# A change to a kernel

A Trainium2 kernel in raw Bass for eight cores. Each change is traced through the code before it is run; then its result is given, and at the end why.

## The inputs

From the reference program:

~~~python
D_MODEL = 1024
BATCH = 8
SEQ = 2048
DEPTH = 1
CHUNK = 128
A_GROUPS = 8
A_GROUP_DIM = D_MODEL // A_GROUPS
A_WIDTH = A_GROUPS * A_GROUP_DIM
B_HEADS = 16
B_HEAD_DIM = D_MODEL // B_HEADS
B_WIDTH = B_HEADS * B_HEAD_DIM
DILATED_PATTERNS = ((128, 1), (512, 4), (2048, 16))
N_BRANCHES = 2
D_FF = 4 * D_MODEL
EPS = 1e-6
IN_SPLITS = (A_WIDTH, 2 * A_WIDTH, 2 * A_WIDTH + B_WIDTH, 2 * A_WIDTH + 2 * B_WIDTH,
             2 * A_WIDTH + 3 * B_WIDTH, 2 * A_WIDTH + 3 * B_WIDTH + D_MODEL)
IN_COLS = 2 * A_WIDTH + 3 * B_WIDTH + N_BRANCHES * D_MODEL
kernel_name = "hybrid_gmlp_dilated_alibi_block"
def setup_inputs(seed: int = 0) -> dict:
    key = jax.random.key(seed)
    ks = jax.random.split(key, 20)
    f32 = jnp.float32
    def nrm(k, shape, scale):
        return jax.random.normal(k, shape, f32) * scale
    def gain(k, n):
        return 1.0 + nrm(k, (DEPTH, n), 0.02)
    return {
        "x": nrm(ks[0], (BATCH, SEQ, D_MODEL), 1.0),
        "norm_mix_pre": gain(ks[1], D_MODEL),
        "w_in": nrm(ks[2], (DEPTH, D_MODEL, IN_COLS), D_MODEL ** -0.5),
        "b_gate": nrm(ks[3], (DEPTH, N_BRANCHES, D_MODEL), 0.02),
        "ln_v_g": gain(ks[4], A_WIDTH),
        "ln_v_b": nrm(ks[5], (DEPTH, A_WIDTH), 0.02),
        "w_s": nrm(ks[6], (DEPTH, A_GROUPS, CHUNK, CHUNK), 0.5 * CHUNK ** -0.5),
        "b_s": 1.0 + nrm(ks[7], (DEPTH, A_GROUPS, CHUNK), 0.02),
        "w_a_proj": nrm(ks[8], (DEPTH, A_WIDTH, D_MODEL), A_WIDTH ** -0.5),
        "w_b_proj": nrm(ks[9], (DEPTH, B_WIDTH, D_MODEL), B_WIDTH ** -0.5),
        "w_out": nrm(ks[10], (DEPTH, D_MODEL, D_MODEL), D_MODEL ** -0.5),
        "norm_mix_post": gain(ks[11], D_MODEL),
        "norm_ffn_pre": gain(ks[12], D_MODEL),
        "w_ff1": nrm(ks[13], (DEPTH, D_MODEL, D_FF), D_MODEL ** -0.5),
        "w_ff2": nrm(ks[14], (DEPTH, D_FF, D_MODEL), D_FF ** -0.5),
        "norm_ffn_post": gain(ks[15], D_MODEL),
    }
~~~

## The kernel

This version passes the check below. Parts that the changes do not touch are left out, as marked.

~~~python
import math
from contextlib import ExitStack
import numpy as np
import ml_dtypes
import concourse.bass as bass
import concourse.mybir as mybir
from concourse.bass_utils import run_bass_kernel_spmd
F32 = mybir.dt.float32
BF16 = mybir.dt.bfloat16
AF = mybir.ActivationFunctionType
ALU = mybir.AluOpType
EPS = 1e-6
SEQ = 2048
DM = 1024
NCORES = 8
class Sched:
    ENGS = ("pe", "act", "dve", "pool", "sp")
    def __init__(self, nc):
        self.nc = nc
        self.es = ExitStack()
        self.lists = {e: [] for e in self.ENGS}
        self.sem = {e: self.es.enter_context(nc.semaphore("s_" + e)) for e in self.ENGS}
        self.cnt = {e: 0 for e in self.ENGS}
        self.waited = {e: {} for e in self.ENGS}
        self.lastw = {}
        self.readers = {}
        self.dma_sems = {}
        self.dma_cnt = {}
    def _need(self, eng, dep):
        key, sem, val = dep
        if key == eng and eng == "pe":
            return
        w = self.waited[eng]
        if w.get(key, 0) >= val:
            return
        w[key] = val
        self.lists[eng].append(("wait", sem, val))
    def _deps(self, eng, reads, writes):
        for b in list(reads) + list(writes):
            d = self.lastw.get(b)
            if d is not None:
                self._need(eng, d)
        for b in writes:
            for d in self.readers.get(b, ()):
                self._need(eng, d)
    def _mark(self, tok, reads, writes):
        for b in writes:
            self.lastw[b] = tok
            self.readers[b] = []
        for b in reads:
            self.readers.setdefault(b, []).append(tok)
    def op(self, eng, fn, reads=(), writes=(), signal=True):
        self._deps(eng, reads, writes)
        if signal:
            self.cnt[eng] += 1
            self.lists[eng].append(("op", fn, self.sem[eng], 1))
            tok = (eng, self.sem[eng], self.cnt[eng])
        else:
            self.lists[eng].append(("op", fn, None, 0))
            tok = (eng, self.sem[eng], self.cnt[eng] + 1)
        self._mark(tok, reads, writes)
    def dma(self, queue, fn, chan, reads=(), writes=()):
        if chan not in self.dma_sems:
            self.dma_sems[chan] = self.es.enter_context(self.nc.semaphore("d_" + str(chan)))
            self.dma_cnt[chan] = 0
        self._deps(queue, reads, writes)
        self.dma_cnt[chan] += 16
        sem = self.dma_sems[chan]
        self.lists[queue].append(("op", fn, sem, 16))
        tok = ("dma_" + str(chan), sem, self.dma_cnt[chan])
        self._mark(tok, reads, writes)
    def alias(self, new, olds):
        for nk in new:
            toks = self.readers.setdefault(nk, [])
            for o in olds:
                d = self.lastw.get(o)
                if d is not None:
                    toks.append(d)
                toks += self.readers.get(o, [])
    def barrier(self):
        toks = [(e, self.sem[e], self.cnt[e]) for e in ("pe", "act", "dve", "pool") if self.cnt[e] > 0]
        toks += [("dma_" + str(c), self.dma_sems[c], self.dma_cnt[c]) for c in self.dma_sems]
        for e in self.ENGS:
            for t in toks:
                if t[0] != e:
                    self._need(e, t)
                elif e != "pe":
                    self._need(e, t)
# ... lines 89 to 91 left out
        def replay(lst, e):
            for it in lst:
                if it[0] == "wait":
                    e.wait_ge(it[1], it[2])
                else:
                    ins = it[1](e)
                    if it[2] is not None:
                        ins.then_inc(it[2], it[3])
        with nc.Block() as block:
            @block.tensor
            def _(e):
                replay(lists["pe"], e)
            @block.scalar
            def _(e):
                replay(lists["act"], e)
            @block.vector
            def _(e):
                replay(lists["dve"], e)
            @block.gpsimd
            def _(e):
                replay(lists["pool"], e)
            @block.sync
            def _(e):
                replay(lists["sp"], e)
        self.es.close()
class Arena:
    def __init__(self, nc, off):
        self.nc = nc
        self.off = off
    def get(self, name, shape, dt):
        size = (2 if dt == BF16 else 4) * math.prod(shape[1:])
        off = (self.off + 31) // 32 * 32
        self.off = off + size
        return self.nc.alloc_sbuf_tensor_at("sb_" + name, list(shape), dt, offset=off)
def blkk(T, rows, p, blk):
    if p == 0:
        return T[rows, 128 * blk:128 * blk + 128]
    if p == 1:
        s = 512 * (blk % 4) + blk // 4
        return T[rows, s:s + 509:4]
    return T[rows, blk:SEQ:16]
def blkq(T, rows, p, blk, n=1):
    if p == 0:
        return T[rows, 128 * blk:128 * blk + 128 * n]
    if p == 1:
        c, b = blk // 4, blk % 4
        return T[rows, :].rearrange("p (b m c i) -> p b m c i", b=16, m=4, c=4)[:, 4 * b:4 * b + 4 * n, :, c, :]
    return T[rows, :].rearrange("p (b r i) -> p b r i", b=16, r=16)[:, :, blk, :]
def build_nc():
    nc = bass.Bass("TRN2", target_bir_lowering=False)
    def din(name, shape, dt=F32):
        return nc.dram_tensor(name, list(shape), dt, kind="ExternalInput").ap()
# ... lines 144 to 163 left out
    out_d = nc.dram_tensor("out", [SEQ, DM], F32, kind="ExternalOutput").ap()
    w1s_d = nc.dram_tensor("w1_bf", [8, 128, 4096], BF16).ap()
    w2s_d = nc.dram_tensor("w2_bf", [8, 128, 4096], BF16).ap()
    vs_d = nc.dram_tensor("v_tok", [2, SEQ, 192], BF16).ap()
    S = Sched(nc)
    top = ExitStack()
    psP = [top.enter_context(nc.psum_tensor(n, [128, 1024], F32)) for n in ("psa", "pss0", "pss1", "psc")]
    ps = [psP[k // 2][:, 512 * (k % 2):512 * (k % 2) + 512] for k in range(8)]
    PK = [f"ps{k}" for k in range(8)]
# ... lines 173 to 194 left out
    VT = ar.get("VT", [128, SEQ], BF16)
    EBh = [ar.get(f"EBh{i}", [128, 10, 128], BF16) for i in range(2)]
    NET, NPT, LAG = 3, 5, 2
    Et = [ar.get(f"Et{i}", [128, 1024], BF16) for i in range(NET)]
    o_pt = ar.off
    PT = [ar.get(f"PT{i}", [128, 1024], BF16) for i in range(NPT)]
# ... lines 201 to 217 left out
    NGV = 6
# ... lines 219 to 223 left out
    BS = ara.get("BS", [128, 8, 128], F32)
# ... lines 225 to 227 left out
    R = at("R", o_acc, [128, 8, 128], F32)
    def mm(out, lhsT, rhs, start, stop, reads, writes, signal):
        S.op("pe", lambda e: e.matmul(out, lhsT=lhsT, rhs=rhs, start=start, stop=stop, skip_group_check=True),
             reads=reads, writes=writes, signal=signal)
    def rsq(col, eps, keys):
        S.op("act", lambda e: e.activation(out=col, in_=col, func=AF.Ln, scale=1.0, bias=eps), reads=[], writes=keys)
        S.op("act", lambda e: e.activation(out=col, in_=col, func=AF.Exp, scale=-0.5), reads=[], writes=keys)
    def load(queue, dst, src, key, reads=(), after=()):
        S._deps(queue, after, ())
        S.dma(queue, lambda e: e.dma_start(out=dst, in_=src), key, reads=reads, writes=[key])
    conv = [(w1s_d[i], w1_d[i], f"w1s{i}") for i in range(8)] + [(w2s_d[i], w2_d[i], f"w2s{i}") for i in range(8)]
    HT = [f"hT{i}" for i in range(16)]
    def wload(hp, after=(), js=(1, 0, 2)):
        d = hp % 2
        for j in js:
            load("pool", wqkv[d][:, j, :, :].rearrange("p k c -> p (k c)"), wqkv_d[8 * j + hp], f"wqkv{d}{j}", after=after)
# ... lines 244 to 246 left out
    VA = [V0[i] + V1[i] + [f"vaug{i}_2"] for i in range(2)]
    for i in range(2):
        S.op("pool", lambda e, i=i: e.memset(vaug[i][:, 0:16, 64:128], 1.0), reads=[], writes=V0[i])
    def p1_sq(i):
        b = i % 8
        load("sp", xt[b][:], x_d[128 * i:128 * i + 128, :], f"xt{b}")
        if i == 0:
            load("sp", gbc[:], gains_d[0:1, :].partition_broadcast(128), "gbc")
        S.op("act", lambda e: e.activation(out=junk[:], in_=xt[b][:], func=AF.Square, scale=1.0 / 32, accum_out=rstd[:, i:i + 1]),
             reads=[f"xt{b}"], writes=["junk", f"rstd{i}"])
    def p1_nrm(tiles):
        rsq(rstd[:, tiles[0]:tiles[-1] + 1], EPS, [f"rstd{i}" for i in tiles])
        for i in tiles:
            b = i % 8
            S.op("dve", lambda e, i=i, b=b: e.scalar_tensor_tensor(out=xn[b][:], in0=xt[b][:], scalar=rstd[:, i:i + 1],
                                                                   in1=gbc[:], op0=ALU.mult, op1=ALU.mult),
                 reads=[f"xt{b}", f"rstd{i}", "gbc"], writes=[f"xn{b}"])
    def p1_tr(i):
        b = i % 8
        pk = 2 + i % 4
        pbf = ps[pk].bitcast(BF16)
        for kc in range(8):
            S.op("pe", lambda e, kc=kc: e.transpose(out=pbf[:, kc * 128:(kc + 1) * 128],
                                                    in_=xn[b][:, kc * 128:(kc + 1) * 128], identity=ident[:]),
                 reads=[f"xn{b}", "ident"], writes=[PK[pk]], signal=(kc == 7))
        o = hT[:, i // 4, :, 128 * (i % 4):128 * (i % 4) + 128]
        S.op("dve", lambda e: e.tensor_copy(out=o, in_=pbf.rearrange("p (k t) -> p k t", k=8)),
             reads=[], writes=[PK[pk], f"hT{i}"])
# ... lines 275 to 277 left out
    def fbank():
        pk = min((0, 1, 6, 7) if head[0] else (0, 1), key=lambda b: used[b])
        pctr[0] += 1
        used[pk] = pctr[0]
        return pk
# ... lines 283 to 300 left out
        def copy():
            S.op("act", lambda e: e.activation(**args), reads=[], writes=[PK[pk], key])
# ... lines 303 to 324 left out
    def vout(hp, w):
        d = hp % 2
        S.dma("sp", lambda e: e.dma_start(out=vs_d[d, 512 * w:512 * w + 512, :].rearrange("(b p) c -> p b c", p=128),
                                          in_=vaug[d][:, 4 * w:4 * w + 4, :]), f"vw{d}{w}",
              reads=[V0[d][w]], writes=[f"vs{d}{w}"])
    def vin1(hp, w):
        d = hp % 2
        S.dma("sp", lambda e: e.dma_start(out=vaug[d][:, 16 + 4 * w:20 + 4 * w, :],
                                          in_=vs_d[d, 512 * w:512 * w + 512, :].rearrange("(i c) e -> i c e", c=4)), f"vp{d}{w}",
              reads=[f"vs{d}{w}"], writes=[V1[d][w]])
    def vin2(hp):
        d = hp % 2
        S.dma("sp", lambda e: e.dma_start(out=vaug[d][:, 32:48, :], in_=vs_d[d].rearrange("(i r) e -> i r e", r=16)), f"vq{d}",
              reads=[f"vs{d}{w}" for w in range(4)], writes=[f"vaug{d}_2"])
    def vraw(n, hf):
        pk = fbank()
        for kc in range(8):
            mm(ps[pk], hT[:, n // 4, kc, 128 * (n % 4):128 * (n % 4) + 128], wv[:, kc, 512 * hf:512 * hf + 512],
               kc == 0, kc == 7, [f"hT{n}", f"wv{kc}"], [PK[pk]], kc == 7)
        S.op("act", lambda e: e.activation(out=vr[n][:, 512 * hf:512 * hf + 512], in_=ps[pk], func=AF.Copy),
             reads=[], writes=[PK[pk], f"vr{n}"])
# ... lines 346 to 348 left out
    def warm(n):
        for _ in range(n):
            mm(ps[7], ident[:], ident[:].unsqueeze(1).broadcast_to([128, 4, 128]), True, True, ["ident"], [PK[7]], False)
# ... lines 352 to 386 left out
    ACC = [f"{a}{h}_{n}" for a in ("acc", "ld") for h in range(2) for n in range(4)]
    DEN = [f"db{h}_{n}" for h in range(2) for n in range(4)]
# ... lines 389 to 394 left out
    def run_deferred(force=False):
        while deferred and (force or deferred[0][0] <= gs[0]):
            deferred.pop(0)[1]()
# ... lines 398 to 430 left out
    for hp in range(8):
# ... lines 432 to 449 left out
        def emit_s(k, hp=hp, d=d, jobs=jobs):
            J = jobs[k]
# ... lines 452 to 463 left out
            W = max(c + 128 * abs(nq) for _, nq, c in J["parts"])
# ... lines 465 to 475 left out
        def emit_m(k, d=d, jobs=jobs):
            J = jobs[k]
            p, W, e, ek, pt, ptk = J["p"], J["W"], Et[J["g_"] % NET], f"Et{J['g_'] % NET}", J["pt"], J["ptk"]
            v3 = lambda T: T[:].rearrange("p (h c) -> p h c", h=2)
            EB = EBh[d][:].rearrange("p (h e) q -> p h e q", h=2)
            rk = [ek, f"EBh{d}"]
            cur1 = EB[:, :, 2 * p, :]
            if p == 2 or (p == 1 and J["n"] == 0):
                for h in range(2):
                    S.op("dve", lambda en, h=h: en.tensor_tensor(
                        out=v3(pt)[:, h, :].rearrange("p (a q) -> p a q", q=128), in0=v3(e)[:, h, :].rearrange("p (a q) -> p a q", q=128),
                        in1=EB[:, h, 2 * p:2 * p + 1, :].broadcast_to([128, 4, 128]), op=ALU.mult), reads=rk, writes=[ptk])
            elif W == 512:
                for h in range(2):
                    eb2 = EB[:, h, 2 * p:2 * p + 2, :].rearrange("p a q -> p (a q)")
                    S.op("dve", lambda en, h=h, eb2=eb2: en.tensor_tensor(
                        out=v3(pt)[:, h, :].rearrange("p (a q) -> p a q", q=256), in0=v3(e)[:, h, :].rearrange("p (a q) -> p a q", q=256),
                        in1=eb2.unsqueeze(1).broadcast_to([128, 2, 256]), op=ALU.mult), reads=rk, writes=[ptk])
            else:
                S.op("dve", lambda en: en.tensor_tensor(
                    out=v3(pt)[:, :, 0:256].rearrange("p h (a q) -> p h a q", a=2), in0=v3(e)[:, :, 0:256].rearrange("p h (a q) -> p h a q", a=2),
                    in1=EB[:, :, 2 * p:2 * p + 2, :], op=ALU.mult), reads=rk, writes=[ptk])
                S.op("dve", lambda en: en.tensor_tensor(out=v3(pt)[:, :, 256:384], in0=v3(e)[:, :, 256:384], in1=cur1, op=ALU.mult),
                     reads=rk, writes=[ptk])
        def emit_pv(k, d=d, hp=hp, jobs=jobs):
            J = jobs[k]
# ... lines 502 to 504 left out
            for h in range(2):
                ac, ack = ps[6 + h], PK[6 + h]
                lw = lambda blk, h=h: vaug[d][:, blk, 64 * h:64 * h + 128]
                if first:
                    for r in range(16):
                        T = PT2[r // 4]
# ... lines 511 to 534 left out
            if last:
                def fin():
                    sl = slice(512 * n, 512 * n + 512)
                    S.op("act", lambda e: e.activation(out=denbc[:, sl], in_=denbc[:, sl], func=AF.Exp, scale=-1.0),
                         reads=[], writes=[f"db0_{n}", f"db1_{n}"])
                    S.op("dve", lambda e: e.tensor_tensor(out=ybT[:, n, hp, :], in0=acc[:, sl], in1=denbc[:, sl], op=ALU.mult),
                         reads=[f"acc{h}_{n}" for h in range(2)] + [f"db{h}_{n}" for h in range(2)], writes=[f"yb{hp}_{n}"])
                deferred.append((gs[0] + (12 if hp < 7 else 4), fin))
# ... lines 543 to 561 left out
    GC = lambda n: gcs[n // 8][:, n % 8, :]
# ... lines 563 to 565 left out
    PTK = [f"PT{i}" for i in range(NPT)] + [f"PTs{i}" for i in range(4)]
# ... lines 567 to 574 left out
    def vtile(n):
        pk = 2 * ((n - 4) % 3)
# ... lines 577 to 589 left out
        S.op("dve", lambda e: e.tensor_copy(out=rstdv[:, n:n + 1], in_=bst[:, 13:14]), reads=["bst"], writes=["rstdv"])
        S.op("dve", lambda e: e.tensor_scalar(out=nmean[:, n:n + 1], in0=bst[:, 12:13], scalar1=-1.0, scalar2=0.0, op0=ALU.mult, op1=ALU.add),
             reads=["bst"], writes=[f"nm{n}"])
    def vtile2(n):
        gvn, gk = gvof(n)
        if vpos[n] % 2:
            S.op("dve", lambda e: e.scalar_tensor_tensor(out=GC(n), in0=gvn[:], scalar=nmean[:, n:n + 1], in1=lgbc[:], op0=ALU.add, op1=ALU.mult),
                 reads=[gk + "h0", gk + "h1", f"nm{n}", "lgbc"], writes=[f"gc{n}"])
            return
        S.op("act", lambda e: e.activation(out=gvn[:], in_=gvn[:], func=AF.Identity, bias=nmean[:, n:n + 1]),
             reads=[f"nm{n}"], writes=[gk + "h0", gk + "h1"])
        S.op("pool", lambda e: e.tensor_tensor(out=GC(n), in0=gvn[:], in1=lgbc[:], op=ALU.mult), reads=[gk + "h0", gk + "h1", "lgbc"], writes=[f"gc{n}"])
    S.alias([f"gv{i}h{h}" for i in range(NGV) for h in range(2)], ["VT", "EBh0", "EBh1", "PT0"] + [f"Et{i}" for i in range(NET)])
    S.alias(["R"], ACC)
    run_deferred(True)
    S.op("pool", lambda e: e.tensor_tensor(out=wsTf[:], in0=wsTf[:], in1=maskt[:].unsqueeze(1).broadcast_to([128, 8, 128]),
                                           op=ALU.mult), reads=["wsTf", "maskt"], writes=["wsTf"])
    for i in range(17):
        if i and vorder[i - 1] < 4:
            j = vorder[i - 1]
            S.alias([f"gc{8 + 2 * j}", f"gc{9 + 2 * j}"], [f"vr{j}"])
        if i < 16:
            vtile(vorder[i])
        if i:
            vtile2(vorder[i - 1])
        if i % 4 == 1:
            dst, src, key = conv.pop(0)
            load("pool", dst, src, key, after=[f"gc{vorder[i - 1]}"])
    def mkR(hf):
        mm(ps[hf], onesf[:], wsTf[:, 4 * hf:4 * hf + 4, :].rearrange("p g t -> p (g t)"), True, True,
           ["onesf", "wsTf"], [PK[hf]], True)
        for gi in range(4):
            g = 4 * hf + gi
            S.op("dve", lambda e, g=g, gi=gi: e.scalar_tensor_tensor(
                out=R[:, g, :], in0=ps[hf][:, 128 * gi:128 * gi + 128], scalar=lb[:, g:g + 1], in1=BS[:, g, :],
                op0=ALU.mult, op1=ALU.add), reads=["lb", "BS"], writes=[PK[hf], "R"])
    assert not deferred
    for w in range(1, 4):
        S.alias([f"ya{c}_{w}" for c in range(8)], [f"gv{i}h{h}" for i in (2 * w - 2, 2 * w - 1) for h in range(2)])
    wg = [at(f"wg{i}", o_wv + 8192 * i, [128, 4, 8, 128], BF16) for i in range(2)]
    S.alias([f"wg{i}{j}" for i in range(2) for j in range(4)], [f"wv{k}" for k in range(8)])
    def wgload(cb):
        b = cb % 2
        srcs = [wg_d[cb], wg_d[8 + cb], wa_d[cb], wb_d[cb]]
        for j in (0, 1, 3, 2):
            load("pool", wg[b][:, j, :, :].rearrange("p k c -> p (k c)"), srcs[j], f"wg{b}{j}")
    def mkwsn(n):
        b = n % 2
        S.op("dve", lambda e: e.tensor_scalar(out=wsn[b][:], in0=wsTf[:], scalar1=rstdv[:, n:n + 1], scalar2=1.0,
                                              op0=ALU.mult, op1=ALU.mult),
             reads=["wsTf", "rstdv"], writes=[f"wsn{b}"])
    def gate_mm(n):
        b = n % 2
        for hf in range(2):
            pk = (2 * n + hf) % 4
            for gi in range(4):
                g = 4 * hf + gi
                mm(ps[pk][:, 128 * gi:128 * gi + 128], GC(n)[:, 128 * g:128 * g + 128], wsn[b][:, g, :], gi == 0, True,
                   [f"gc{n}", f"wsn{b}"], [PK[pk]], gi == 3)
    def gate_ev(n):
        for hf in range(2):
            pk = (2 * n + hf) % 4
            tb = (2 * n + hf) % 2
            S.op("dve", lambda e, hf=hf, pk=pk, tb=tb: e.tensor_tensor(
                out=tmpm[tb][:].rearrange("p a t -> p (a t)"), in0=ps[pk],
                in1=R[:, 4 * hf:4 * hf + 4, :].rearrange("p a t -> p (a t)"), op=ALU.add),
                reads=["R"], writes=[PK[pk], f"tmpm{tb}"])
            yv = yaT[:, n // 4, 4 * hf:4 * hf + 4, 128 * (n % 4):128 * (n % 4) + 128]
            S.op("pool", lambda e, yv=yv, tb=tb: e.tensor_tensor(out=yv, in0=yv, in1=tmpm[tb][:], op=ALU.mult),
                 reads=[f"tmpm{tb}"], writes=[f"ya{c}_{n // 4}" for c in range(4 * hf, 4 * hf + 4)])
    gsteps = []
    for w in range(4):
        for cb in range(8):
            pk = 4 + (cb + 2) % 4
            for kc in range(8):
                mm(ps[pk], wua[:, cb, kc, :], hT[:, w, kc, :], kc == 0, kc == 7,
                   [f"wua{cb}"] + HT[4 * w:4 * w + 4], [PK[pk]], kc == 7)
            S.op("act", lambda e, cb=cb, w=w, pk=pk: e.activation(out=yaT[:, w, cb, :], in_=ps[pk], func=AF.Gelu_apprx_tanh),
                 reads=[], writes=[PK[pk], f"ya{cb}_{w}"])
            if gsteps:
                gsteps.pop(0)()
            if w == 0 and cb in (1, 5):
                mkR(cb // 4)
            if cb == 3:
                dst, src, key = conv.pop(0)
                load("pool", dst, src, key, after=[f"ya{cb}_{w}"])
        if w == 0:
            rsq(rstdv, EPS, ["rstdv"])
            mkwsn(0)
            gsteps += [lambda: None] * 2
        for n in range(4 * w, 4 * w + 4):
            gsteps.append(lambda n=n: (gate_mm(n), mkwsn(n + 1) if n < 15 else None))
            gsteps.append(lambda n=n: gate_ev(n))
        if w == 0:
            wgload(0)
        if w == 1:
            wgload(1)
    merged = at("merged", base, [128, 4, 8, 512], BF16)
    S.alias([f"mg{w}" for w in range(4)], [f"wua{k}" for k in range(8)] + [f"gc{n}" for n in range(8, 16)])
    wout = at("wout", base + 32768, [128, 8, 1024], BF16)
    arc = Arena(nc, o_den)
    sg = [arc.get(f"sg{i}", [128, 512], F32) for i in range(2)]
    xo = [at("xo0", o_lg, [128, DM], F32), arc.get("xo1", [128, DM], F32)]
    xoq = []
    ard = Arena(nc, o_pt + 1024)
    gb3 = ard.get("gb3", [128, 3, DM], F32)
    junk3 = ard.get("junk3", [128, DM], BF16)
    assert ard.off <= o_den
    st3 = at("st3", o_wv + 16384, [128, 32], F32)
    S.alias(["sg0", "sg1", "xo1"], DEN)
    S.alias(["xo0"], ["lgbc"])
    S.op("dve", lambda e: e.tensor_scalar(out=bg[:], in0=bg[:], scalar1=0.5, scalar2=0.0, op0=ALU.mult, op1=ALU.add),
         reads=["bg"], writes=["bg"])
    S.op("dve", lambda e: e.tensor_scalar(out=bgn[:], in0=bg[:], scalar1=-2.0, scalar2=0.0, op0=ALU.mult, op1=ALU.add),
         reads=["bg"], writes=["bgn"])
    def cgroup(cb, w, po, tanh=True, hook=(), bk=(0, 1, 2, 3)):
        hook = list(hook)
        b = cb % 2
        acts = [hT, hT, yaT, ybT]
        rd = [HT[4 * w:4 * w + 4], HT[4 * w:4 * w + 4], [f"ya{c}_{w}" for c in range(8)], [f"yb{h}_{w}" for h in range(8)]]
        for j in (0, 1, 3, 2):
            pk = po + bk[j]
            for kc in range(8):
                mm(ps[pk], wg[b][:, j, kc, :], acts[j][:, w, kc, :], kc == 0, kc == 7, [f"wg{b}{j}"] + rd[j], [PK[pk]], kc == 7)
            if hook:
                hook.pop(0)()
            if j < 2 and tanh:
                S.op("act", lambda e, j=j, pk=pk: e.activation(out=sg[j][:], in_=ps[pk], func=AF.Tanh, scale=0.5,
                                                               bias=bg[:, 8 * j + cb:8 * j + cb + 1]),
                     reads=["bg"], writes=[PK[pk], f"sg{j}"])
            elif j < 2:
                S.op("act", lambda e, j=j, pk=pk: e.activation(out=sg[j][:], in_=ps[pk], func=AF.Exp, scale=-1.0,
                                                               bias=bgn[:, 8 * j + cb:8 * j + cb + 1]),
                     reads=["bgn"], writes=[PK[pk], f"sg{j}"])
                S.op("act", lambda e, j=j: e.activation(out=sg[j][:], in_=sg[j][:], func=AF.Ln, scale=1.0, bias=1.0),
                     reads=[], writes=[f"sg{j}"])
                S.op("act", lambda e, j=j: e.activation(out=sg[j][:], in_=sg[j][:], func=AF.Exp, scale=-1.0),
                     reads=[], writes=[f"sg{j}"])
            else:
                o, g, gk, ok = (sg[1], sg[1], "sg1", "sg1") if j == 3 else (sg[0], sg[0], "sg0", "sg0")
                S.op("dve", lambda e, pk=pk, o=o, g=g: e.scalar_tensor_tensor(out=o[:], in0=g[:], scalar=1.0 if tanh else 2.0, in1=ps[pk],
                                                                              op0=ALU.add if tanh else ALU.mult, op1=ALU.mult),
                     reads=[gk], writes=[PK[pk], ok])
        S.op("dve", lambda e: e.tensor_tensor(out=merged[:, w, cb, :], in0=sg[0][:], in1=sg[1][:], op=ALU.add),
             reads=["sg0", "sg1"], writes=[f"mg{w}"])
    hid = hT[:].rearrange("p w k t -> p (w k) t")
    x1s = [at("x1a", o_acc, [128, 4, DM], F32), at("x1b", o_wv, [128, 4, DM], F32)]
    xn3 = [at(f"xn3{i}", o_yb + 2048 * i, [128, DM], BF16) for i in range(4)]
    h2T = at("h2T", base + 49152, [128, 8, 512], BF16)
    w1b = [at("w1b0", o_yb + 8192, [128, 8, 512], BF16), at("w1b1", base + 49152 + 8192, [128, 8, 512], BF16)]
    w2b = [at(f"w2b{i}", o_yb + 16384 + 8192 * i, [128, 8, 512], BF16) for i in range(2)]
    fsb = at("fsb", base + 49152 + 16384, [128, 4, DM], F32)
    xoctr = [0]
    def sqr(src, col, reads, writes):
        S.op("act", lambda e: e.activation(out=junk3[:, 0:src.shape[-1]], in_=src, func=AF.Square, scale=1.0 / 32,
                                           accum_out=st3[:, col:col + 1]), reads=reads, writes=writes + ["junk3", f"st3_{col}"])
    def xload(w, ti):
        i = 4 * w + ti
        b = xoctr[0] % 2
        xoctr[0] += 1
        xoq.append(b)
        load("sp", xo[b][:], x_d[128 * i:128 * i + 128, :], f"xo{b}")
    def front_mm(w, ti, pp):
        i = 4 * w + ti
        x1 = x1s[w % 2][:, ti, :]
        x1k = f"x1_{w % 2}_{ti}"
        b = xoq.pop(0)
        pks = [PK[2 * pp], PK[2 * pp + 1]]
        for hf in range(2):
            for kc in range(8):
                mm(ps[2 * pp + hf], merged[:, w, kc, 128 * ti:128 * ti + 128], wout[:, kc, 512 * hf:512 * hf + 512],
                   kc == 0, kc == 7, [f"mg{w}", f"wout{kc}"], [pks[hf]], kc == 7)
        sc = 2 * ti
        sqr(psP[pp][:], sc, [], pks)
        rsq(st3[:, sc:sc + 1], 4 * EPS, [f"st3_{sc}"])
        S.op("dve", lambda e: e.scalar_tensor_tensor(out=x1, in0=psP[pp][:], scalar=st3[:, sc:sc + 1], in1=gb3[:, 0, :],
                                                     op0=ALU.mult, op1=ALU.mult),
             reads=[f"st3_{sc}", "gb30"], writes=pks + [x1k])
        S.op("dve", lambda e: e.tensor_tensor(out=x1, in0=x1, in1=xo[b][:], op=ALU.add), reads=[f"xo{b}"], writes=[x1k])
    def front_nrm(w, ti):
        x1 = x1s[w % 2][:, ti, :]
        x1k = f"x1_{w % 2}_{ti}"
        sc = 2 * ti
        sqr(x1, sc + 1, [x1k], [])
        rsq(st3[:, sc + 1:sc + 2], EPS, [f"st3_{sc + 1}"])
        S.op("dve", lambda e: e.scalar_tensor_tensor(out=xn3[ti][:], in0=x1, scalar=st3[:, sc + 1:sc + 2], in1=gb3[:, 1, :],
                                                     op0=ALU.mult, op1=ALU.mult),
             reads=[x1k, f"st3_{sc + 1}", "gb31"], writes=[f"xn3{ti}"])
    def front_tr(ti):
        S.dma("sp", lambda e: e.dma_start_transpose(out=h2T[:, :, 128 * ti:128 * ti + 128], in_=xn3[ti][:]), f"h2t{ti}",
              reads=[f"xn3{ti}"], writes=["h2T"])
    def ff2_evict(ti, hf, pk):
        S.op("act", lambda e: e.activation(out=fsb[:, ti, 512 * hf:512 * hf + 512], in_=ps[pk], func=AF.Copy),
             reads=[], writes=[PK[pk], f"fsb{ti}"])
    def store(i, ti, c):
        S.dma("sp", lambda e: e.dma_start(out=out_d[128 * i:128 * i + 128, c], in_=fsb[:, ti, c]), f"xs{ti}{c.start}",
              reads=[f"fsb{ti}"], writes=[f"outd{ti}{c.start}"])
    def tail_tile(w, ti):
        x1k = f"x1_{w % 2}_{ti}"
        sc = 8 + 2 * ti
        f = fsb[:, ti, :]
        sqr(f, sc, [f"fsb{ti}"], [])
        rsq(st3[:, sc:sc + 1], EPS, [f"st3_{sc}"])
        S.op("dve", lambda e: e.scalar_tensor_tensor(out=f, in0=f, scalar=st3[:, sc:sc + 1], in1=gb3[:, 2, :],
                                                     op0=ALU.mult, op1=ALU.mult),
             reads=[f"st3_{sc}", "gb32"], writes=[f"fsb{ti}"])
        S.op("dve", lambda e: e.tensor_tensor(out=f, in0=f, in1=x1s[w % 2][:, ti, :], op=ALU.add),
             reads=[x1k], writes=[f"fsb{ti}"])
        store(4 * w + ti, ti, slice(0, DM))
    def end_a(ti):
        sqr(fsb[:, ti, 0:512], 16 + 2 * ti, [f"fsb{ti}"], [])
        S.op("dve", lambda e: e.tensor_tensor(out=fsb[:, ti, 0:512], in0=fsb[:, ti, 0:512], in1=gb3[:, 2, 0:512], op=ALU.mult),
             reads=["gb32"], writes=[f"fsb{ti}"])
    def end_b(ti, pk):
        a, b = 16 + 2 * ti, 17 + 2 * ti
        x1, x1k = x1s[1][:, ti, :], f"x1_1_{ti}"
        lo, hi = fsb[:, ti, 0:512], fsb[:, ti, 512:1024]
        sqr(ps[pk], b, [], [PK[pk]])
        S.op("dve", lambda e: e.tensor_tensor(out=st3[:, a:a + 1], in0=st3[:, a:a + 1], in1=st3[:, b:b + 1], op=ALU.add),
             reads=[f"st3_{b}"], writes=[f"st3_{a}"])
        rsq(st3[:, a:a + 1], EPS, [f"st3_{a}"])
        S.op("dve", lambda e: e.scalar_tensor_tensor(out=lo, in0=lo, scalar=st3[:, a:a + 1], in1=x1[:, 0:512], op0=ALU.mult, op1=ALU.add),
             reads=[f"st3_{a}", x1k], writes=[f"fsb{ti}"])
        store(12 + ti, ti, slice(0, 512))
        S.op("dve", lambda e: e.scalar_tensor_tensor(out=hi, in0=ps[pk], scalar=st3[:, a:a + 1], in1=gb3[:, 2, 512:1024],
                                                     op0=ALU.mult, op1=ALU.mult),
             reads=[f"st3_{a}", "gb32"], writes=[PK[pk], f"fsh{ti}"])
        S.op("dve", lambda e: e.tensor_tensor(out=hi, in0=hi, in1=x1[:, 512:1024], op=ALU.add), reads=[x1k], writes=[f"fsh{ti}"])
        S.dma("sp", lambda e: e.dma_start(out=out_d[128 * (12 + ti):128 * (12 + ti) + 128, 512:1024], in_=hi), f"xs{ti}512",
              reads=[f"fsh{ti}"], writes=[f"outd{ti}512"])
    mgw = [at(f"mgw{i}", base + 8192 * i, [128, 8, 512], BF16) for i in range(4)]
    w1r = [(w1b[0], "w1b0"), (w1b[1], "w1b1"), (mgw[0], "mgw0")]
    w2r = [(w2b[0], "w2b0"), (w2b[1], "w2b1"), (mgw[1], "mgw1")]
    w1c, w2c = [0], [0]
    def W1(fq):
        dst, dk = w1r[w1c[0] % 3]
        w1c[0] += 1
        load("pool", dst[:].rearrange("p k c -> p (k c)"), w1s_d[fq], dk, [f"w1s{fq}"])
        w1q.append((dst, dk))
    w1q = []
    for cb in range(6):
        for w in range(4):
            cgroup(cb, w, 4, hook=[gsteps.pop(0) for _ in range(min(4, len(gsteps)))])
            if cb < 4 and w in (0, 2):
                dst, src, key = conv.pop(0)
                load("pool", dst, src, key, after=[f"mg{w}"])
        if cb + 2 < 8:
            wgload(cb + 2)
        if cb == 0:
            S.alias([f"wout{k}" for k in range(8)], [f"gc{n}" for n in range(8)])
            for k in range(8):
                load("pool", wout[:, k, :], wo_d[k], f"wout{k}")
            S.alias(["gb30", "gb31", "gb32", "junk3"], ["wsTf", "maskt", "onesf", "BS", "wsn0", "wsn1", "tmpm0", "tmpm1"])
            for k in range(3):
                load("sp", gb3[:, k, :], gains_d[k + 1:k + 2, :].partition_broadcast(128), f"gb3{k}")
    assert not conv
    S.alias([f"x1_0_{t}" for t in range(4)], ACC + ["R"])
    xload(0, 0)
    cgroup(6, 0, 0)
    cgroup(7, 0, 4)
    S.alias([f"xn3{t}" for t in range(4)], [f"yb{h}_0" for h in range(8)])
    S.alias(["h2T"], [f"ya{c}_0" for c in range(8)])
    xload(0, 1)
    cgroup(6, 1, 0, False)
    front_mm(0, 0, 2)
    xload(0, 2)
    cgroup(7, 1, 0, False, [lambda: front_nrm(0, 0)])
    S.alias(["w1b0"], [f"yb{h}_1" for h in range(8)])
    S.alias(["w1b1"], [f"ya{c}_1" for c in range(8)])
    W1(0)
    W1(1)
    front_mm(0, 1, 2)
    xload(0, 3)
    cgroup(6, 2, 0, False, [lambda: front_nrm(0, 1), lambda: front_tr(0)])
    front_mm(0, 2, 2)
    cgroup(7, 2, 0, False, [lambda: front_nrm(0, 2), lambda: front_tr(1)])
    S.alias(["w2b0", "w2b1"], [f"yb{h}_{w}" for h in range(8) for w in (2, 3)])
    front_mm(0, 3, 2)
    cgroup(6, 3, 0, False, [lambda: front_nrm(0, 3), lambda: front_tr(2), lambda: front_tr(3)])
    cgroup(7, 3, 0, False, bk=(4, 5, 1, 0))
    HID = [f"hid{fb}" for fb in range(32)]
    S.alias(HID, HT)
    S.alias([f"fsb{t}" for t in range(4)], [f"ya{c}_{w}" for c in range(8) for w in (2, 3)])
    S.alias([f"x1_1_{t}" for t in range(4)], [f"wg{i}{j}" for i in range(2) for j in range(4)])
    S.alias(["w2b0", "w2b1"], [f"yb{h}_{w}" for h in range(8) for w in (2, 3)])
    w2x = at("w2x", o_yb, [128, 8, 512], BF16)
    S.alias(["mgw0"], ["mg0"])
    def w2load(w, hf, q):
        if w < 3:
            dst, dk = w2r[w2c[0] % 3]
            w2c[0] += 1
        else:
            dst, dk = [(w2b[0], "w2b0"), (w2b[1], "w2b1"), (mgw[1], "mgw1"), (mgw[2], "mgw2"),
                       (mgw[3], "mgw3"), (w2x, "w2x"), (h2T, "h2T"), (w1b[0], "w1b0")][4 * hf + q]
        load("pool", dst[:].rearrange("p f c -> p (f c)"), w2s_d[4 * hf + q], dk, [f"w2s{4 * hf + q}"])
        return dst, dk
    for w in range(4):
        A, B = 4 * (w % 2), 4 - 4 * (w % 2)
        if w < 3:
            xload(w + 1, 0)
            xload(w + 1, 1)
        wq = []
        for fb in range(32):
            fq, f4 = fb // 4, fb % 4
            if f4 == 0:
                while len(w1q) < min(8, fq + 3):
                    W1(len(w1q))
                wt, wk = w1q[fq]
            pk = A + (fb + 2) % 4
            for kc in range(8):
                mm(ps[pk], wt[:, kc, 128 * f4:128 * f4 + 128], h2T[:, kc, :], kc == 0, kc == 7,
                   [wk, "h2T"], [PK[pk]], kc == 7)
            S.op("act", lambda e, fb=fb, pk=pk: e.activation(out=hid[:, fb, :], in_=ps[pk], func=AF.Relu),
                 reads=[], writes=[PK[pk], f"hid{fb}"])
            S.op("dve", lambda e, fb=fb: e.tensor_tensor(out=hid[:, fb, :], in0=hid[:, fb, :], in1=hid[:, fb, :], op=ALU.mult),
                 reads=[], writes=[f"hid{fb}"])
            if w < 3 and fb % 6 == 3 and fb < 24:
                front_mm(w + 1, fb // 6, B // 2 + fb // 6 % 2)
                if fb // 6 < 2:
                    xload(w + 1, 2 + fb // 6)
            if w < 3 and fb % 6 == 5 and fb < 24:
                front_nrm(w + 1, fb // 6)
            if w > 0 and fb % 6 == 0 and fb < 24:
                tail_tile(w - 1, fb // 6)
        w1q.clear()
        if w < 3:
            for ti in range(4):
                front_tr(ti)
        if w == 0:
            S.alias(["mgw1"], ["mg1"])
        if w == 3:
            S.alias(["w2x"], [f"xn3{t}" for t in range(4)])
            S.alias(["mgw2"], ["mg2"])
            S.alias(["mgw3"], ["mg3"])
        wq = [w2load(w, i // 4, i % 4) for i in range(3 if w < 3 else 8)]
        for hf in range(2):
            K0 = B if hf == 0 else A
            for q in range(4):
                if w == 3 and hf == 1:
                    continue
                dst, dk = wq[4 * hf + q]
                for f8 in range(8):
                    fb = 8 * q + f8
                    for ti in range(4):
                        mm(ps[K0 + ti], hid[:, fb, 128 * ti:128 * ti + 128], dst[:, f8, :], fb == 0, fb == 31,
                           [dk, f"hid{fb}"], [PK[K0 + ti]], fb == 31 or (f8 == 7 and ti == 3))
                if w < 3 and len(wq) < 8:
                    wq.append(w2load(w, len(wq) // 4, len(wq) % 4))
                    if len(wq) == 8:
                        W1(0)
                        W1(1)
                        W1(2)
            if w == 3 and hf == 1:
                for ti in range(4):
                    for fb in range(32):
                        dst, dk = wq[4 + fb // 8]
                        mm(ps[K0 + ti], hid[:, fb, 128 * ti:128 * ti + 128], dst[:, fb % 8, :], fb == 0, fb == 31,
                           [dk], [PK[K0 + ti]], fb == 31)
                    end_b(ti, K0 + ti)
            else:
                for ti in range(4):
                    ff2_evict(ti, hf, K0 + ti)
                    if w == 3:
                        end_a(ti)
    S._deps("sp", [f"outd{ti}{c}" for ti in range(4) for c in (0, 512)], ())
    top.close()
    S.emit()
    return nc
_CACHE = {}
def _consts():
    if "c" in _CACHE:
        return _CACHE["c"]
    bf = ml_dtypes.bfloat16
    ident = np.eye(128, dtype=np.float32)
    k = np.arange(128)[:, None].astype(np.float64)
    q = np.arange(128)[None, :].astype(np.float64)
    pos = np.arange(128)
    p0 = 16 * (pos % 8) + pos // 8
    p1 = 32 * (pos // 32) + 4 * (pos % 8) + pos // 8 % 4
    prm = [p0, p1, pos]
    mask = (k <= q).astype(np.float32)
    eb = np.zeros((128, 80, 128), np.float32)
    dils = (1.0, 4.0, 16.0)
    for h in range(16):
        slope = 2.0 ** (-8.0 * (h + 1) / 16.0)
        for p in range(3):
            cur = np.where(k <= q, np.exp(-slope * dils[p] * (q - k)), 0.0)
            prev = np.where(k >= q, np.exp(-slope * dils[p] * (q + 128.0 - k)), 0.0)
            cur, prev = cur[:, prm[p]], prev[:, prm[p]]
            if p < 2:
                eb[:, h * 5 + 2 * p, :] = cur
                eb[:, h * 5 + 2 * p + 1, :] = prev
            else:
                eb[:, h * 5 + 4, :] = cur
    c = {"ident": ident.astype(bf), "mask": mask, "onesf": np.ones((128, 128), np.float32), "eb": eb.astype(bf)}
    _CACHE["c"] = c
    return c
def kernel(x, norm_mix_pre, w_in, b_gate, ln_v_g, ln_v_b, w_s, b_s, w_a_proj, w_b_proj, w_out,
           norm_mix_post, norm_ffn_pre, w_ff1, w_ff2, norm_ffn_post):
    f = lambda a: np.ascontiguousarray(np.asarray(a, dtype=np.float32))
    x = f(x)
    shared = dict(_consts())
    def kblk(w):
        w = f(w)
        nb = w.shape[1] // 128
        return np.ascontiguousarray(w.reshape(8, 128, nb, 128).transpose(2, 1, 0, 3)).reshape(nb, 128, 1024)
    win = np.asarray(w_in)[0]
    shared["w_u"] = kblk(win[:, 0:1024])
    shared["w_v"] = f(win[:, 1024:2048]).reshape(8, 128, 1024)
    shared["w_qkv"] = kblk(win[:, 2048:5120])
    shared["w_g"] = kblk(win[:, 5120:7168])
    shared["w_a"] = kblk(np.asarray(w_a_proj)[0])
    shared["w_b"] = kblk(np.asarray(w_b_proj)[0])
    shared["w_o"] = f(np.asarray(w_out)[0]).reshape(8, 128, 1024)
    w1 = f(np.asarray(w_ff1)[0]).reshape(8, 128, 8, 512).transpose(2, 1, 0, 3)
    shared["w_1"] = np.ascontiguousarray(w1).reshape(8, 128, 4096)
    w2 = f(np.asarray(w_ff2)[0]).reshape(4, 8, 128, 2, 512).transpose(3, 0, 2, 1, 4)
    shared["w_2"] = np.ascontiguousarray(w2).reshape(8, 128, 4096)
    shared["wsT"] = np.ascontiguousarray(f(w_s)[0].transpose(2, 0, 1))
    shared["b_s"] = f(b_s)[0].reshape(1, 1024)
    shared["ln_g_row"] = f(ln_v_g)[0].reshape(1, 1024)
    shared["ln_b"] = np.ascontiguousarray(f(ln_v_b)[0].reshape(8, 128).T)
    shared["b_gate"] = np.ascontiguousarray(f(b_gate)[0].reshape(2, 8, 128).transpose(2, 0, 1).reshape(128, 16))
    shared["gains"] = np.ascontiguousarray(np.stack([f(norm_mix_pre)[0], f(norm_mix_post)[0], f(norm_ffn_pre)[0],
                                                     f(norm_ffn_post)[0]], axis=0))
    if "nc" not in _CACHE:
        _CACHE["nc"] = build_nc()
    nc = _CACHE["nc"]
# ... lines 1018 to 1025 left out
~~~

## The check

Each version is built for the chip and then run in the instruction-level simulator with its race detector on. The run must end, and the outputs must be finite and agree with the reference within bounds. A version can fail by a data race, a semaphore race, a deadlock, NaN or inf, wrong values, a read of memory that it has not written, or a refusal by the build. The simulator fills memory that was never written with NaN and refuses most reads of bytes that still belong to an earlier tile.

## Change 1, to the kernel above

~~~diff
--- before.py
+++ after.py
@@ -804,17 +804,17 @@
         a, b = 16 + 2 * ti, 17 + 2 * ti
         x1, x1k = x1s[1][:, ti, :], f"x1_1_{ti}"
         lo, hi = fsb[:, ti, 0:512], fsb[:, ti, 512:1024]
-        sqr(ps[pk], b, [], [PK[pk]])
+        sqr(ps[pk], b, [PK[pk]], [])
+        S.op("dve", lambda e: e.tensor_tensor(out=hi, in0=ps[pk], in1=gb3[:, 2, 512:1024], op=ALU.mult),
+             reads=[PK[pk], "gb32"], writes=[f"fsh{ti}"])
         S.op("dve", lambda e: e.tensor_tensor(out=st3[:, a:a + 1], in0=st3[:, a:a + 1], in1=st3[:, b:b + 1], op=ALU.add),
              reads=[f"st3_{b}"], writes=[f"st3_{a}"])
         rsq(st3[:, a:a + 1], EPS, [f"st3_{a}"])
         S.op("dve", lambda e: e.scalar_tensor_tensor(out=lo, in0=lo, scalar=st3[:, a:a + 1], in1=x1[:, 0:512], op0=ALU.mult, op1=ALU.add),
              reads=[f"st3_{a}", x1k], writes=[f"fsb{ti}"])
         store(12 + ti, ti, slice(0, 512))
-        S.op("dve", lambda e: e.scalar_tensor_tensor(out=hi, in0=ps[pk], scalar=st3[:, a:a + 1], in1=gb3[:, 2, 512:1024],
-                                                     op0=ALU.mult, op1=ALU.mult),
-             reads=[f"st3_{a}", "gb32"], writes=[PK[pk], f"fsh{ti}"])
-        S.op("dve", lambda e: e.tensor_tensor(out=hi, in0=hi, in1=x1[:, 512:1024], op=ALU.add), reads=[x1k], writes=[f"fsh{ti}"])
+        S.op("dve", lambda e: e.scalar_tensor_tensor(out=hi, in0=hi, scalar=st3[:, a:a + 1], in1=x1[:, 512:1024], op0=ALU.mult, op1=ALU.add),
+             reads=[f"st3_{a}", x1k], writes=[f"fsh{ti}"])
         S.dma("sp", lambda e: e.dma_start(out=out_d[128 * (12 + ti):128 * (12 + ti) + 128, 512:1024], in_=hi), f"xs{ti}512",
               reads=[f"fsh{ti}"], writes=[f"outd{ti}512"])
     mgw = [at(f"mgw{i}", base + 8192 * i, [128, 8, 512], BF16) for i in range(4)]
~~~

### Trace

1. The diff is one hunk inside `end_b`, with three edits.
- `sqr(ps[pk], b, [], [PK[pk]])` becomes `sqr(ps[pk], b, [PK[pk]], [])`. The ScalarE Square now lists the PSUM bank key under reads. It touches `ps[pk]`, `junk3` and `st3[:, b]`.
- A VectorE `tensor_tensor` is added directly after it: `hi = ps[pk] * gb3[:, 2, 512:1024]`, with reads `[PK[pk], "gb32"]` and writes `fsh{ti}`.
- The last two VectorE ops on `hi` are replaced by one `scalar_tensor_tensor`, `hi = hi * st3[:, a] + x1[:, 512:1024]`, which has no PSUM operand.

2. Indices. `end_b` runs only for `w == 3 and hf == 1`. There `A = 4 * (3 % 2) = 4`, `B = 0` and `K0 = A = 4`. For ti = 0, 1, 3 this gives pk = 4, 5, 7, columns (a, b) = (16, 17), (18, 19), (22, 23), all inside `st3` of shape [128, 32]. Each `ps[pk]` is 512 fp32 columns on 128 partitions, so one whole 2 KiB bank in all four quadrants.

3. Producer order. The 32 matmuls of tile ti write `PK[K0 + ti]` with `signal = fb == 31`, so `lastw[PK[pk]]` ends as the PE token N of the last matmul, and `readers` is emptied. `_deps` takes `lastw` for `list(reads) + list(writes)`. The Square on act waits for `s_pe >= N`, and the new multiply on dve waits for `s_pe >= N` too. The increment is attached to the matmul by `then_inc`, so both reads follow the finished sum.

4. Is the new VectorE read of `ps[pk]` ordered against the ScalarE read of the same bank? The waits that `_deps("dve", ...)` emits for the new op are listed by key:
- `PK[pk]`, a read: `lastw` only, which is the PE token. The Square's token sits in `readers[PK[pk]]`, and that list is consulted only in `for b in writes`.
- `gb32`: the load of that gain row.
- `fsh{ti}`, a write: no printed line writes, reads or aliases this name earlier, so there is no `lastw` and there are no readers.

None of these is the act token of this Square.

5. Could an earlier VectorE wait cover it? For ti = 0, the highest act count dve has waited on comes from `end_a(3)`, whose write to `fsb3` waits for the Square of `fsb[:, 3, 0:512]`. That is earlier than the Square in `end_b(0, 4)`. For ti = 1, dve has waited for the Exp of `rsq` in `end_b(0)`, again earlier than the Square of tile 1. Tile 3 follows the same pattern. The first dve wait on this Square is in the next op, the add with `reads=[f"st3_{b}"]`, issued after the PSUM read. In the other direction, the Square waits on `junk3` and `st3_{b}`, which carry no token of the new dve op. In the old code the dve read listed `PK[pk]` under writes and also read `st3_{a}` after `rsq`, so it ran after the Square; both links are gone.

6. Does read against read count as a fault? The Trainium skill, page "PSUM — Partial Sum Buffer", states that two different engines on one bank and quadrant at once raise `PSUM_COLLISION`, a ScalarE read with a VectorE read included, and that colliding readers mostly get wrong data. Both engines are released by the same event, `s_pe >= N`, and then stream all 512 columns of bank 4. This is an unordered bank conflict, first at ti = 0 and repeated on banks 5, 6 and 7.

7. The earlier write to `hi`. `fsb[:, ti, 512:1024]` was last read by the `store` of `tail_tile(2, ti)`, under the name `fsb{ti}`. `ff2_evict(ti, 0, ...)` on act writes `fsb{ti}` and so waits for that DMA's full count. The dve op in `end_a(ti)` waits on act after that evict and comes before `end_b` on the dve queue. The chain orders the new write after the store.

8. The fused op. It writes `fsh{ti}`, so `_need` emits a dve self-wait on the multiply; only pe skips self-waits. It reads `st3_{a}` after `rsq` and `x1k` after `front_mm(3, ti, ...)`. The final DMA reads `fsh{ti}` and waits for it. The arithmetic `(ps * g) * rstd + x1` equals the old `(ps * rstd) * g + x1` up to fp32 rounding.

9. Legality and reuse. The new multiply has one PSUM input and one SBUF input, all fp32 and [128, 512]. The fused op has SBUF inputs that both start at partition 0. No printed matmul writes banks 4 to 7 after their `end_b` reads, and no space is added. `emit` is partly left out; its printed `replay` only plays back the listed waits.

10. Values, SBUF ordering, semaphores and operands all close. The one open item is steps 4 to 6: the ScalarE Square and the new VectorE multiply read the same PSUM bank with no wait between them, on every tile of the last block. The missing order holds on every schedule, and the shared release makes overlap likely. The forecast is a data race in the form of a PSUM bank conflict, met first on `ps[4]` in `end_b(0, 4)`.

Verdict before the run: it fails with a data race (chance of passing: 17 in 100).

### Result

The version failed with a data race.

~~~text
PsumBankConflict: PSUM bank conflict (core 0): Activation READ(pss1) and the earlier DVE READ(pss1) both use PSUM bank 4, partitions 0-31, and nothing orders them: the earlier instruction is DVE instruction #907 and engine Activation is only synchronized with DVE instructions through #902.
Prior Instruction I-14015 : DVE TensorTensor out=[dt.float32@sb_fsb_142_set+512:[[4096, 128], [1, 512]]] in=[dt.float32@pss1_set:[[1024, 128], [1, 512]], dt.float32@sb_gb3_128_set+2560:[[3072, 128], [1, 512]]] op=AluOpType.mult  update:S[s_dve]++1
Current Instruction I-11881 : ACT Activation out=[dt.bfloat16@sb_junk3_129_set:[[1024, 128], [1, 512]], dt.float32@sb_st3_130_set+17:[[32, 128], [1, 1]]] in=[dt.float32@pss1_set:[[1024, 128], [1, 512]], 0, 0.03125, 0] func=ActivationFunctionType.Square  update:S[s_act]++1
~~~

## Trying a fix

Steps 4 to 6 found it. Current I-11881 is the ScalarE Square, earlier I-14015 (DVE #907) the new multiply, both on bank 4; Activation is synchronized with DVE only through #902. Listing `PK[pk]` under the multiply's writes makes VectorE wait for the Square's token.

~~~diff
--- before.py
+++ after.py
@@ -807,5 +807,5 @@
         sqr(ps[pk], b, [PK[pk]], [])
         S.op("dve", lambda e: e.tensor_tensor(out=hi, in0=ps[pk], in1=gb3[:, 2, 512:1024], op=ALU.mult),
-             reads=[PK[pk], "gb32"], writes=[f"fsh{ti}"])
+             reads=["gb32"], writes=[PK[pk], f"fsh{ti}"])
         S.op("dve", lambda e: e.tensor_tensor(out=st3[:, a:a + 1], in0=st3[:, a:a + 1], in1=st3[:, b:b + 1], op=ALU.add),
              reads=[f"st3_{b}"], writes=[f"st3_{a}"])
~~~

`_deps` now walks `readers[PK[pk]]` for the multiply, so it waits for the matmul and the Square on each of banks 4 to 7. The Square waits on nothing of that multiply, so no cycle arises. No space is added, and the arithmetic stays as in step 8. The store of `hi` is still ordered through `fsh{ti}`. The remaining risk is a second fault that the first report hid; the chains in step 7 speak against it. Chance of passing: 95 in 100.

The patched version passed the check.

The run confirms that one wait for the Square closes the conflict on banks 4 to 7, and that the early multiply and the fused op keep the values within bounds; the patched version was not run on a chip. The patch cures the fault. It gives up only the overlap of the two reads of one bank, which was the fault itself, and keeps the rest of the change. The printed code shows no second place to mend.

## Why change 1 failed

The rule comes from the Trainium skill, page "PSUM — Partial Sum Buffer": two engines must not use one bank and quadrant at once, two reads included. A chip would be harmed if the reads overlap, by `PSUM_COLLISION` and mostly wrong read data (not run).

Before the change, the Square and the VectorE read of `ps[pk]` both listed the bank key under writes, and the VectorE read also took `st3_{a}` after `rsq`. Either link alone ordered them.

The trace in hindsight. Step 4 decided it, step 5 excluded cover by an earlier wait, and step 6 supplied the bank rule.

The failing run settles that the check rejects read against read, and it confirms bank 4 as the first report. The repeat on banks 5, 6 and 7 follows from the code, but no run reported it. The patched version keeps the fused op and the early write to `hi`, consistent with steps 7 and 8. Step 9 noted the partly left-out `emit` without relying on it.

To carry over. When a PSUM key moves from writes to reads in a scheduler that orders reads only after the last writer, list every other engine that reads that bank and find the wait between them. Two engines reading one bank and quadrant must still be ordered.
